# A change to a kernel

A Trainium2 kernel in raw Bass. Each change is traced through the code before it is run; then its result is given, and at the end why.

## The inputs

From the reference program:

~~~python
D_MODEL = 1024
BATCH = 1
SEQ = 256
DEPTH = 1
MEM_LEN = 256
D_MIX = D_MODEL
D_RWKV = D_MIX // 2
D_CONV = D_MIX - D_RWKV
RWKV_HEAD = 64
RWKV_HEADS = D_RWKV // RWKV_HEAD
CONV_WIDTH = 31
DECAY_LORA = 64
AAA_LORA = 64
MV_LORA = 32
GATE_LORA = 128
XA_HEADS = 4
XA_HEAD_DIM = D_MODEL // XA_HEADS
D_FF = -(-8 * D_MODEL // (3 * 256)) * 256
RMS_EPS = 1e-6
LN_EPS = 1e-5
GN_EPS = 64e-5
DECAY_SCALE = math.exp(-0.5)
N_RWKV_COLS = 3 * D_RWKV + DECAY_LORA + AAA_LORA + GATE_LORA
N_IN_FIRST = 2 * D_CONV + N_RWKV_COLS
N_IN_REST = N_IN_FIRST + MV_LORA
DEPTH_2 = 2
N_MIXERS = 2
N_A_LAYERS = (DEPTH_2 + N_MIXERS - 1) // N_MIXERS
N_B_LAYERS = DEPTH_2 // N_MIXERS
ATTN_HEAD_DIM = 128
ATTN_HEADS = D_MODEL // ATTN_HEAD_DIM
MOBA_BLOCK = 256
MOBA_TOPK = 3
Q_CHUNK = 128
ROPE_THETA = 10000.0
SSM_EXPAND = 2
SSM_D_INNER = SSM_EXPAND * D_MODEL
SSM_HEAD_DIM = 64
SSM_HEADS = SSM_D_INNER // SSM_HEAD_DIM
SSM_GROUPS = 8
SSM_HEADS_PER_GROUP = SSM_HEADS // SSM_GROUPS
def setup_inputs(seed=0):
    out = dict(first_inputs(seed))
    for name, value in second_inputs(seed + 1).items():
        if name != "x":
            out[name + "_2"] = value
    return out
def setup_inputs(seed=0):
    import zlib
    import numpy as np
    out = dict(_drawn_inputs(seed))
    spreads = {}
    factors = {'conv_ln_b': 3.551,
     'k_k': 7.281,
     'lnx_b': 4.956,
     'ffn1_norm_2': 3.38,
     'ffn2_norm_2': 3.835,
     'attn_q_norm_2': 8.0,
     'attn_k_norm_2': 8.0,
     'ssm_conv_b_2': 4.496,
     'ssm_norm_2': 8.103}
    for name, (base, spread) in spreads.items():
        noise = np.random.default_rng([zlib.crc32(name.encode()), seed]).standard_normal(out[name].shape)
        drawn = base * np.exp(spread * noise) if base else spread * noise
        out[name] = __import__('jax').numpy.asarray(drawn.astype(out[name].dtype))
    for name, factor in factors.items():
        out[name] = (out[name] * factor).astype(out[name].dtype)
    return out
~~~

## The kernel

This version passes the check below. Parts that the changes do not touch are left out, as marked.

~~~python
import math
from collections import namedtuple
from contextlib import ExitStack
import concourse.bass as bass
from concourse import mybir
F32 = mybir.dt.float32
F32R = mybir.dt.float32r
I32 = mybir.dt.int32
ALU = mybir.AluOpType
ACT = mybir.ActivationFunctionType
AX = mybir.AxisListType
P = 128
T = 256
TT = T // P
D = 1024
KC = D // P
# ... lines 17 to 21 left out
G = 8
# ... lines 23 to 34 left out
NSLOTS = _n
PCOLS = [("gain", 80), ("ssm_norm", 16), ("mu", 14), ("w0", 4), ("a0", 4), ("k_k", 4), ("k_a", 4), ("r_k", 4),
         ("lnx_g", 4), ("lnx_b", 4), ("conv_w", 124), ("conv_b", 4), ("ln_g", 4), ("ln_b", 4),
         ("sconv_w", 128), ("sconv_b", 32), ("wa_up", 512), ("g_up", 512), ("w_dt", 256)]
# ... lines 39 to 45 stand in the diff
        out[name] = (at, width)
        at += width
    return out, at
PAT, NP_ = offsets(PCOLS)
RAT, NR_ = offsets(PROWS)
CAT, NC_ = offsets(CCOLS)
def build_program(nc, W, cols, rows, post_gains, consts, x_in, mem_in, pos_in, out):
    with ExitStack() as ctx:
        def sb(name, words, dt=F32):
            return ctx.enter_context(nc.sbuf_tensor(name, [P, words], dt))
        def sem(name):
            return ctx.enter_context(nc.semaphore(name))
        raw = sb("raw_weights", R * 2048)[:].rearrange("p (h n) -> p h n", n=1024)
        w_hi = sb("w_hi", H * 1024, F32R)[:].rearrange("p (h n) -> p h n", n=1024)
# ... lines 60 to 67 stand in the diff
        sg_t = sb("silu_gate", 1024)
        sg = sg_t[:].rearrange("p (q n) -> p q n", q=2)
        post_gain = sb("post_gain", D)
        ptab = sb("ptab", NP_)
        rtab = sb("rtab", NR_)
        ctab = sb("ctab", NC_)
        small = sb("small", 1400)
# ... lines 75 to 84 stand in the diff
            return ptab[:, at:at + n]
        def row(name):
            at, w = RAT[name]
            return rtab[:, at:at + w]
        def cn(name, i=0, n=None):
            at, w = CAT[name]
            n = w if n is None else n
            return ctab[:, at + i:at + i + n]
        ident = cn("ident")
        used_small = [0]
        def sm(n):
            used_small[0] += n
            assert used_small[0] <= 1400
            return small[:, used_small[0] - n:used_small[0]]
        ssq, ms, std, rstd = sm(4), sm(2), sm(2), sm(2)
        warm = sm(1)
        yssq, yms, ystd, yrstd = sm(4), sm(2), sm(2), sm(2)
        def region(at, words):
            assert at + words <= ARENA, (at, words)
            return arena[:, at:at + words]
        o = 0
        pin_r = region(o, 3598); o += 3598
# ... lines 107 to 109 left out
        Q_r = region(o, 3584); o += 3584
        Q = Q_r.rearrange("p (c t) -> p c t", c=14)
        r_f, k_f, v_f = Q_r[:, 0:1024], Q_r[:, 1024:2048], Q_r[:, 2048:3072]
        conv = region(o, 1024); o += 1024
        usig = conv
        MEM = region(o, 2048).rearrange("p (t d) -> p t d", t=TT)
        glu = region(o, 1024); o += 1024
        decay = region(o, 1024); o += 1024
        a_f = region(o, 1024); o += 1024
        g_f = region(o, 1024); o += 1024
        kk = region(o, 1024); o += 1024
        V_t = region(o, 1024).rearrange("p (t d) -> p t d", t=TT); o += 1024
        K_t = xn_t[:, 0:1024].rearrange("p (t d) -> p t d", t=TT)
        B_t = xn_t[:, 1024:2048].rearrange("p (t d) -> p t d", t=TT)
        kept = [region(o + 512 * i, 512) for i in range(8)]; o += 8 * 512
# ... lines 125 to 129 left out
        Zn = region(o, 1024).rearrange("p (q c v) -> p q c v", q=2, c=4); o += 1024
# ... lines 131 to 134 left out
        tmp = region(o, 1024); o += 1024
# ... lines 136 to 139 left out
        YF = YF_r.rearrange("p (c t) -> p c t", c=KC)
        qT = region(0, 2048).rearrange("p (c t) -> p c t", c=KC)
        kT2 = region(2048, 2048).rearrange("p (c t) -> p c t", c=KC)
        v2 = region(4096, 2048).rearrange("p (t d) -> p t d", t=TT)
        q_r = region(6144, 2048)
        k_r = region(8192, 2048)
        kmT = region(14336, 2048).rearrange("p (c t) -> p c t", c=KC)
        vm = region(16384, 2048).rearrange("p (t d) -> p t d", t=TT)
        prob = region(10240, 2048).rearrange("p (s m) -> p s m", s=8)
        probT = region(12288, 2048).rearrange("p (h k t) -> p h k t", h=4, k=2)
        rt1 = region(14336, 2048)
        rt2 = region(16384, 2048)
        o = 0
        xsT_r = region(o, 4096); o += 4096
        xsT = xsT_r.rearrange("p (c t) -> p c t", c=16)
        y_s = xsT_r.rearrange("p (t d) -> p t d", t=TT)
        bcT = region(o, 4096).rearrange("p (c t) -> p c t", c=16); o += 4096
        xtok_r = region(o, 4096); o += 4096
# ... lines 158 to 164 stand in the diff
        xdt = region(o, 512).rearrange("p (q n) -> p q n", q=2); o += 512
        xdec = region(o, 512).rearrange("p (q n) -> p q n", q=2); o += 512
        stT = region(o, 512).rearrange("p (q n) -> p q n", q=2); o += 512
        dx = region(o, 512).rearrange("p (q n) -> p q n", q=2); o += 512
        junk = region(o, 256); o += 256
        posf, trig, turns = sm(TT), sm(256), sm(256)
        nmax, psum_, rsum = sm(8), sm(8), sm(8)
# ... lines 172 to 183 stand in the diff
                 "kmT_ready vm_ready kkraw_ready kksq_ready kksum_done kkmax_ready bonus_in bonus_sum_done "
                 "ab_ready tok_done tok_ready gram_done gram_ready invq_done invq_ready invx_done inv_ready "
                 "ru_done ru_ready u_done u_ready z_done z_ready yc_done yc_ready ynvar_ready ynstd_ready "
# ... lines 187 to 190 left out
                 "ang_ready trig_ready dt_done dt_abs dt_exp dt_ln aneg dta_ready acs_done acs_ready decay2_done "
                 "conv4_ready xbc_ready z_ready2 sT_done sT_ready g_cb g_lt g_w g_y g_st g_stready g_xdt g_xdec "
                 "g_yev ys_sq ys_ms ys_std ysn_ready ysT_done ysT_ready").split()
        S = namedtuple("Signals", NAMES)(*[sem(n) for n in NAMES])
# ... lines 195 to 197 left out
        def ffn_half(f, kind, b):
            at = {"G": 3 * b - 1 if b else 0, "U": 3 * b if b else 1, "D": 3 * b + 4 if b < NB - 1 else 32}[kind]
# ... lines 200 to 203 left out
        def _(pool):
            tt = nc.gpsimd.tensor_tensor
            c16 = lambda ap: ap.rearrange("p (s t) -> p s t", s=16)
            for k in range(3):
                if k:
                    pool.wait_ge(S.gain_read, k)
                else:
                    pool.wait_ge(S.pin_ready, 1)
                pool.dma_start(post_gain[:], post_gains[k:k + 1, :].broadcast_to([P, D])).then_inc(S.gain_loaded, 16)
                if k == 0:
                    for n in range(7):
# ... lines 215 to 220 left out
                        tt(tshift.rearrange("p (c t) -> p c t", c=2), pin[:, n % 4, :, 0:T], pin[:, n % 4, :, 1:T + 1],
                            ALU.subtract).then_inc(S.diff_ready, 1)
# ... lines 223 to 257 left out
            for n in range(2 * G):
# ... lines 259 to 271 left out
                tt(r4(dx[:, b, :]), r4(xtok[:, t, gs]), b4(row("d_skip")[:, 4 * g:4 * g + 4]), ALU.mult)\
                    .then_inc(S.g_dx, 1)
# ... lines 274 to 278 left out
        def _(sp):
# ... lines 280 to 291 left out
            sp.wait_ge(S.x_part, 36)
# ... lines 293 to 295 left out
        def _(pe):
            mm = nc.tensor.matmul
# ... lines 298 to 307 left out
            def products(out, lhs, rhs, start, stop):
                mm(out, lhs[0], rhs[0], start=start, stop=False)
                mm(out, lhs[0], rhs[1], start=False, stop=False)
                return mm(out, lhs[1], rhs[0], start=False, stop=stop)
            def feat_half(n, bank, j, i=0, normed=None):
                pe.wait_ge(S.lo_ready, LOOP * i + n + 1)
                for c in range(KC):
                    if normed is not None and c % 2 == 0:
                        pe.wait_ge(S.hT_ready, 8 * normed + c + 2)
                    cs = slice(c * P, (c + 1) * P)
# ... lines 318 to 323 left out
            def rows_half(n, hi, lo, bank, start, stop, i=0, last_of_x=False):
                pe.wait_ge(S.lo_ready, LOOP * i + n + 1)
                for t in range(TT):
                    ts = slice(t * P, (t + 1) * P)
# ... lines 328 to 331 left out
                    if last_of_x and t == 0:
                        last.then_inc(S.y_first, 1)
# ... lines 334 to 484 left out
            for g in range(NCK):
# ... lines 486 to 505 left out
                if g < NCK - 1:
                    for c in range(4):
                        cs = slice(c * P, (c + 1) * P)
# ... lines 509 to 560 left out
            pe.wait_ge(S.x_part, 4)
# ... lines 562 to 580 left out
            for q, src in enumerate((q_r, k_r)):
# ... lines 582 to 587 left out
                for h in range(8):
                    for t in range(TT):
                        at = h % 2 * T + t * P
                        last = nc.tensor.transpose(PS[:, 4 + h // 2, at:at + P], s3[:, t, h * P:(h + 1) * P], ident)
# ... lines 592 to 594 left out
            pe.wait_ge(S.rounded_ready, 1)
# ... lines 596 to 604 left out
            norm(8)
            for n in range(16):
                bank = [4, 5, 6, 7][n % 4]
                if n >= 4:
# ... lines 609 to 627 stand in the diff
                        pe.wait_ge(S.xbc_ready, 32)
                    else:
                        pe.wait_ge(S.sT_ready, n - 3)
                    for q in range(4):
                        if n < 8:
                            src = xsT[:, n % 4 * 4 + q, n // 4 * P:(n // 4 + 1) * P]
                        else:
                            src = bcT[:, (n - 8) * 4 + q, 0:P]
# ... lines 636 to 641 stand in the diff
            rows_matrix("z", 0, first=4)
# ... lines 643 to 660 stand in the diff
                g, t, b = n // 2, n % 2, n % 2
                if t == 0:
                    pe.wait_ge(S.g_xdec, g + 1)
                    if g >= 1:
                        pe.wait_ge(S.g_stready, g)
                    mm(PS[:, 6, 0:256], Btok[:, g, :], xdec[:, g % 2, :], start=True, stop=True).then_inc(S.g_st, 1)
                else:
# ... lines 668 to 670 left out
                    mm(PS[:, 7, 0:256], bcT[:, 8 + g, P:T], stT[:, g % 2, :], start=True, stop=True)
# ... lines 672 to 675 left out
                for r in range(4):
                    last = mm(PS[:, 4 + b, r * 64:(r + 1) * 64], Wd[:, b, r, :], xdt[:, b, r * 64:(r + 1) * 64],
# ... lines 678 to 680 left out
            for n in range(2 * G):
                if n + 1 < 2 * G:
                    front(n + 1)
                back(n)
            def out_transposes(n):
                pe.wait_ge(S.ysn_ready, 2 * n + 2)
                for j in range(2):
                    for t in range(TT):
                        c = 2 * n + j
                        last = nc.tensor.transpose(PS[:, n % 4, j * T + t * P:j * T + (t + 1) * P],
                                                   y_s[:, t, c * P:(c + 1) * P], ident)
# ... lines 692 to 694 left out
            for n in range(8):
                pe.wait_ge(S.ysT_ready, 2 * n + 2)
                for j in range(2):
                    c = (2 * n + j) % KC
                    rows_half(2 * (FIRST["ssm_out"] + n) + j, h_hi[:, c, :], h_lo[:, c, :], 4, n == 0 and j == 0,
# ... lines 700 to 705 left out
        def _(act):
            A = nc.scalar.activation
            cursor = [0]
            def split(last, i=0):
                while cursor[0] <= min(last, 2 * NSLOTS - 1):
# ... lines 711 to 715 left out
                    A(w_hi[:, n % H, :], raw[:, n % (2 * R), :], ACT.Copy).then_inc(S.hi_ready, 1)
# ... lines 717 to 722 left out
            def stats(k, src=X, parts=0):
                for t in range(TT):
                    for h in range(2):
                        hs = slice(h * 512, (h + 1) * 512)
                        if parts:
                            act.wait_ge(S.x_part, 4 * (parts - 1) + 2 * t + h + 1)
# ... lines 729 to 740 left out
            def ysquare(k, bank, name, slot):
                for t in range(TT):
                    if t:
                        done(act, name, slot)
                    else:
                        act.wait_ge(S.y_first, k + 1)
# ... lines 747 to 791 left out
            act.dma_start(ctab[:], consts).then_inc(S.consts_loaded, 16)
            act.dma_start(ptab[:], cols).then_inc(S.params_loaded, 16)
            act.dma_start(rtab[:], rows.broadcast_to([P, NR_])).then_inc(S.rows_loaded, 16)
            act.dma_start(pos_i[:], pos_in).then_inc(S.pos_loaded, 16)
            act.wait_ge(S.warm_ready, 1)
# ... lines 797 to 804 left out
            for n in range(11):
# ... lines 806 to 811 left out
                elif n < 9:
                    A(glu[:, (n - 7) * 512:(n - 6) * 512], PS[:, n % 4, :], ACT.Copy).then_inc(S.pin_ready, 1)
# ... lines 814 to 836 left out
                if n == 4:
                    act.wait_ge(S.g_done, 1)
                    A(g_f, PS[:, 6:8, :].rearrange("p a b -> p (a b)"), ACT.Copy).then_inc(S.g_ready, 1)
# ... lines 840 to 844 left out
            for i, (bank, dst, t) in enumerate(((0, V_t, 0), (1, V_t, 1), (2, K_t, 0), (3, K_t, 1),
                                                (6, B_t, 0), (7, B_t, 1))):
                if i % 2 == 0:
                    A(dst[:, t, :], PS[:, bank, :], ACT.Copy).then_inc(S.tok_ready, 1)
            act.wait_ge(S.ang_ready, 1)
            A(trig, trig, ACT.Sin).then_inc(S.trig_ready, 1)
            for lv in range(5):
                for t in range(TT):
                    act.wait_ge(S.invq_done, 2 * lv + t + 1)
                    A(Qis[t], PS[:, 3 * t, :], ACT.Copy).then_inc(S.invq_ready, 1)
            for g in range(NCK):
                t, cp = g // 2, 64 * (g % 2)
                act.wait_ge(S.ru_done, g + 1)
                A(RU[cp:cp + 64, :], PS[cp:cp + 64, 0, :], ACT.Copy).then_inc(S.ru_ready, 1)
                act.wait_ge(S.u_done, g + 1)
                A(U[cp:cp + 64, :], PS[cp:cp + 64, 1, :], ACT.Copy).then_inc(S.u_ready, 1)
                act.wait_ge(S.yc_done, g + 1)
                A(Y[cp:cp + 64, t, :], PS[cp:cp + 64, 2, :], ACT.Copy).then_inc(S.yc_ready, 1)
# ... lines 863 to 865 left out
            for c in range(4):
                A(YF[:, c, :], PS[:, 6 + c // 2, c % 2 * T:(c % 2 + 1) * T], ACT.Silu, bias=pc("ln_b", c),
                  scale=pc("ln_g", c)).then_inc(S.convY_ready, 1)
            act.wait_ge(S.convY_ready, 4)
            A(h_hi[:, 0:4, :], YF[:, 0:4, :], ACT.Copy).then_inc(S.yf_hi, 1)
# ... lines 871 to 873 left out
            for n in range(2):
                cs = slice(4 + 2 * n, 6 + 2 * n)
                act.wait_ge(S.yT_ready, n + 1)
                A(h_hi[:, cs, :], YF[:, cs, :], ACT.Copy).then_inc(S.yf_hi, 1)
# ... lines 878 to 892 left out
            for b in range(4):
                A(vm[:, b // 2, b % 2 * 512:(b % 2 + 1) * 512], PS[:, b, :], ACT.Copy).then_inc(S.vm_ready, 1)
            to_h(2)
            for n in range(4):
                when_done("wq", n)
                A(qT[:, 2 * n:2 * n + 2, :], PS[:, n, :].rearrange("p (c t) -> p c t", c=2), ACT.Copy)\
                    .then_inc(S.qT_ready, 1)
            attention(0, 1.0 / 16, False)
            def outputs(a, first, banks):
                for n in range(banks):
                    act.wait_ge(S.o_done, [0, 4, 6][a] + n + 1)
                    A(h_hi[:, first + 2 * n:first + 2 * n + 2, :], PS[:, n, :].rearrange("p (c t) -> p c t", c=2),
                      ACT.Copy).then_inc(S.o_hi, 1)
# ... lines 906 to 915 left out
            for q, (dst, bank) in enumerate(((q_r, 0), (k_r, 4))):
                when_done("qk"[q], 3)
                for b in range(4):
                    A(dst[:, b * 512:(b + 1) * 512], PS[:, bank + b, :], ACT.Copy).then_inc(S.qk_evac, 1)
# ... lines 920 to 924 left out
            for b in range(4):
                A(v2[:, b // 2, b % 2 * 512:(b % 2 + 1) * 512], PS[:, b, :], ACT.Copy).then_inc(S.v_ready, 1)
            split(2 * FIRST["attn_o"] + 3)
            for q, dst in enumerate((qT, kT2)):
                act.wait_ge(S.qkT_done, q + 1)
                for n in range(4):
                    A(dst[:, 2 * n:2 * n + 2, :], PS[:, 4 + n, :].rearrange("p (c t) -> p c t", c=2), ACT.Copy)\
# ... lines 932 to 946 left out
            for n in range(16):
                when_done("xbc", n)
                if n >= 4:
                    act.wait_ge(S.xbc_ready, 2 * n - 6)
                for j in range(2):
# ... lines 952 to 958 stand in the diff
                    A(aexp, row("a_log"), ACT.Exp).then_inc(S.aneg, 1)
                    act.wait_ge(S.dt_exp, 1)
                    A(dte, dte, ACT.Ln, bias=1.0).then_inc(S.dt_ln, 1)
# ... lines 962 to 971 left out
            def tokens_in(ns):
                for n in ns:
# ... lines 974 to 976 left out
                    else:
                        dst = Btok[:, (n - 8) * 4:(n - 7) * 4, :].rearrange("p g n -> p (g n)")
                    A(dst, PS[:, 4 + n % 4, :], ACT.Copy).then_inc(S.sT_ready, 1)
# ... lines 980 to 985 stand in the diff
            A(eacs, nacs[:, 32:64], ACT.Exp, scale=-1.0).then_inc(S.decay2_done, 1)
            def gated_square(n):
                g, t = n // 2, n % 2
# ... lines 989 to 993 left out
            for n in range(2 * G):
# ... lines 995 to 1003 left out
                if t == 0:
# ... lines 1005 to 1007 left out
                    A(stT[:, g % 2, :], PS[:, 6, 0:256], ACT.Copy).then_inc(S.g_stready, 1)
# ... lines 1009 to 1012 left out
                if n == G + 3:
                    act.wait_ge(S.ys_ms, 1)
                    A(ysstd[:, 0:G], ysms[:, 0:G], ACT.Sqrt).then_inc(S.ys_std, 1)
            for n in range(2 * G - 3, 2 * G):
                gated_square(n)
            split(2 * FIRST["ssm_out"] + 3)
            for c in range(16):
                if c == KC:
                    act.wait_ge(S.ys_ms, 2)
                    A(ysstd[:, G:2 * G], ysms[:, G:2 * G], ACT.Sqrt).then_inc(S.ys_std, 1)
                act.wait_ge(S.ysT_done, c // 2 + 1)
                if c >= KC:
                    split(2 * FIRST["ssm_out"] + c - KC + 4)
                    act.wait_ge(S.half_done, 2 * FIRST["ssm_out"] + c - KC + 1)
                A(h_hi[:, c % KC, :], PS[:, c // 2 % 4, c % 2 * T:(c % 2 + 1) * T], ACT.Copy,
                  scale=pc("ssm_norm", c)).then_inc(S.ysT_hi, 1)
# ... lines 1029 to 1033 left out
        def _(dve):
            v = nc.vector
            steps = [0]
            def step(ins):
                steps[0] += 1
                ins.then_inc(S.dve_step, 1)
                dve.wait_ge(S.dve_step, steps[0])
            cursor = [0]
            def split(last, i=0):
                while cursor[0] <= min(last, 2 * NSLOTS - 1):
                    n = cursor[0]
                    dve.wait_ge(S.hi_ready, LOOP * i + n + 1)
                    v.tensor_tensor(w_lo[:, n % H, :], raw[:, n % (2 * R), :], w_hi[:, n % H, :].bitcast(F32),
                                    ALU.subtract).then_inc(S.lo_ready, 1)
# ... lines 1048 to 1072 left out
            def ynorm(k, bank):
# ... lines 1074 to 1078 left out
                dve.wait_ge(S.gain_loaded, 16 * (k + 1))
# ... lines 1080 to 1084 left out
                for n, (t, hs, b) in enumerate(parts):
                    if n < 3:
                        nxt = scaled(*parts[n + 1])
                        if n == 2:
                            nxt.then_inc(S.gain_read, 1)
                    v.tensor_tensor(X[:, t, hs], X[:, t, hs], xn[:, t, hs], ALU.add).then_inc(S.x_part, 1)
                    dve.wait_ge(S.x_part, 4 * k + n + 1)
            residuals = [0]
            def residual(bank, factor, name, slot):
# ... lines 1094 to 1097 left out
                dve.wait_ge(S.y_first, first_of_n + 1)
                for t in range(TT):
                    if t:
                        done(dve, name, slot)
                    for h in range(2):
                        hs = slice(h * 512, (h + 1) * 512)
                        v.scalar_tensor_tensor(X[:, t, hs], PS[:, bank + 2 * t + h, :], factor, X[:, t, hs],
                                               ALU.mult, ALU.add).then_inc(S.x_part, 1)
                split(2 * (FIRST[name] + slot) + 3)
            def ffn(f):
                def hidden(b, i=0, ii=0):
# ... lines 1109 to 1116 left out
                    v.tensor_tensor(g_lo[:, b % 2, :, :].rearrange("p j t -> p (j t)"), sg[:, b % 2, :],
                                    g_hi[:, b % 2, :, :].rearrange("p j t -> p (j t)").bitcast(F32),
                                    ALU.subtract).then_inc(S.act_ready, 1)
# ... lines 1120 to 1160 left out
            v.memset(warm, 1.0).then_inc(S.warm_ready, 1)
            stats(0)
            split(1)
            dve.wait_ge(S.params_loaded, 16)
# ... lines 1165 to 1172 stand in the diff
                dve.wait_ge(S.diff_ready, 1 + n)
                c = [12, 4, 6, 0, 2, 8, 10][n]
                for j in range(2):
                    last = v.scalar_tensor_tensor(Q[:, c + j, :], tshift[:, j * T:(j + 1) * T], pc("mu", c + j),
# ... lines 1177 to 1189 left out
            for c in range(4):
                last = v.tensor_scalar(tmpb[:, c * T:(c + 1) * T], a_f[:, c * T:(c + 1) * T], -1.0, pc("k_a", c),
# ... lines 1192 to 1195 left out
            for c in range(4):
                cs = slice(c * T, (c + 1) * T)
                last = v.scalar_tensor_tensor(tmpb[:, cs], r_f[:, cs], pc("r_k", c), k_f[:, cs], ALU.mult, ALU.mult)
            last.then_inc(S.bonus_in, 1)
            dve.wait_ge(S.decay_ready, 2)
            for q in range(16):
                last = v.tensor_tensor_scan(Pc[:, q, 1:65], decay[:, q * 64:(q + 1) * 64], cn("zeros"), 1.0,
                                            ALU.mult, ALU.add)
            last.then_inc(S.scan_done, 1)
            for q in range(16):
                qs = slice(q * 64, (q + 1) * 64)
                last = v.tensor_tensor_scan(invP[:, qs], invP[:, qs], cn("zeros"), 1.0, ALU.mult, ALU.add)
# ... lines 1208 to 1238 left out
                    last = v.tensor_scalar(tr[:, s, t, :], cn("inv_freq"), posf[:, t:t + 1], None, ALU.mult)
# ... lines 1240 to 1254 left out
            def tap_steps(n):
                if len(taps) == 124:
                    dve.wait_ge(S.glu_ready, 1)
                for _ in range(min(n, len(taps))):
                    back, c = taps.pop(0)
                    cs = slice(c * T, (c + 1) * T)
# ... lines 1261 to 1271 left out
            for t in range(TT):
# ... lines 1273 to 1278 left out
                v.tensor_tensor(heads(XiT), grams(0, 256), m24(cn("off1T")), ALU.mult)
                v.tensor_tensor(heads(MT), grams(2, 0), m24(cn("s_lt_t")), ALU.mult)
                v.tensor_tensor(heads(RKT), grams(2, 256), m24(cn("s_le_t")), ALU.mult)
                v.tensor_tensor(heads(RBT), grams(6, 0), m24(cn("s_le_t")), ALU.mult).then_inc(S.gram_ready, 1)
                dve.wait_ge(S.gram_ready, t + 1)
                v.tensor_tensor(h8(XiT), h8(XiT), b8(cn("eye64")), ALU.add)
                step(v.tensor_tensor(h8(Xi), h8(NL), b8(cn("off", 0, 64)), ALU.mult))
                v.tensor_tensor(h8(Xi), h8(Xi), b8(cn("eye64")), ALU.add)
                v.tensor_tensor(h8(Loff), h8(NL), b8(cn("off", 64, 64)), ALU.mult).then_inc(S.inv_ready, 1)
            for lv in range(5):
                for t in range(TT):
# ... lines 1290 to 1295 left out
                        last = v.tensor_tensor(h8(Loff), h8(NL), b8(cn("off", (lv + 2) * 64, 64)), ALU.mult)
                    last.then_inc(S.inv_ready, 1)
                    tap_steps(8)
                    if lv == 0 and t == 0:
                        for c in range(4):
                            cs = slice(c * T, (c + 1) * T)
# ... lines 1302 to 1311 left out
            def head_stats(t):
                ts, sq = slice(8 * t, 8 * t + 8), sqr[:, t * 512:(t + 1) * 512].rearrange("p (h d) -> p h d", h=8)
# ... lines 1314 to 1330 left out
            for t in range(TT):
                v.tensor_scalar(tmp[:, t * 512:(t + 1) * 512], PS[:, 4 + t, :], bag[:, 2 * t:2 * t + 1],
                                crstd[:, t:t + 1], ALU.subtract, ALU.mult).then_inc(S.cn_ready, 1)
            def yf_low(n):
                cs = [slice(0, 4), slice(4, 6), slice(6, 8)][n]
# ... lines 1336 to 1367 left out
            def outputs(a, first, banks):
                for n in range(banks):
                    dve.wait_ge(S.o_hi, [0, 4, 6][a] + n + 1)
                    cs = slice(first + 2 * n, first + 2 * n + 2)
                    v.tensor_tensor(h_lo[:, cs, :], PS[:, n, :].rearrange("p (c t) -> p c t", c=2),
                                    h_hi[:, cs, :].bitcast(F32), ALU.subtract).then_inc(S.o_ready, 1)
# ... lines 1374 to 1387 left out
            for q in range(2):
                when_done("qk"[q], 3)
                dve.wait_ge(S.qk_sq, q + 1)
                qs = slice(q * 16, (q + 1) * 16)
                step(v.tensor_reduce(qkms[:, qs], hd(rt1), AX.X, ALU.add))
                v.tensor_scalar(qkms[:, qs], qkms[:, qs], 1.0 / 128, 1e-6, ALU.mult, ALU.add).then_inc(S.qk_ms, 1)
            for q, (src, gain) in enumerate(((q_r, "q_gain"), (k_r, "k_gain"))):
                split(2 * FIRST["v"] + 3 + q)
                dve.wait_ge(S.qk_std, q + 1)
                qs = slice(q * 16, (q + 1) * 16)
                step(v.reciprocal(qkr[:, qs], qkstd[:, qs]))
                step(v.tensor_tensor(hd(src), hd(src), qkr[:, qs].unsqueeze(2).broadcast_to([P, 16, 128]), ALU.mult))
                v.tensor_tensor(hd(src), hd(src), row(gain).unsqueeze(1).broadcast_to([P, 16, 128]), ALU.mult)\
# ... lines 1401 to 1404 left out
                for t in range(TT):
                    cos = tr[:, 1, t, :].unsqueeze(1).broadcast_to([P, 8, 64])
# ... lines 1407 to 1412 left out
                v.tensor_tensor(hs_(src, 0), hs_(rt1, 0), hs_(rt2, 0), ALU.subtract)
# ... lines 1414 to 1423 left out
            norm(7, ("ffn2", 32))
            ffn(3)
            residual(0, 0.5, "ffn3", 32)
# ... lines 1427 to 1450 stand in the diff
                ps = PS[:, 4 + c // 2 % 4, c % 2 * T:(c % 2 + 1) * T]
                dst = ctmp[:, c // 2 % 4, c % 2 * T:(c % 2 + 1) * T]
                for back in (1, 2):
                    step(v.scalar_tensor_tensor(dst[:, back:T], ps[:, 0:T - back], pc("sconv_w", (3 - back) * 32 + c),
# ... lines 1455 to 1464 stand in the diff
            r4 = lambda ap: ap.rearrange("p (r d) -> p r d", r=4)
            b4 = lambda ap: ap.unsqueeze(2).broadcast_to([P, 4, 64])
            def finish(n):
                g, t, b = n // 2, n % 2, n % 2
                gs = slice(g * 256, (g + 1) * 256)
                y = y_s[:, t, gs]
                dve.wait_ge(S.g_y, n + 1)
                dve.wait_ge(S.g_dx, n + 1)
# ... lines 1473 to 1478 left out
            def group_means(half):
                dve.wait_ge(S.ys_sq, G * (half + 1))
                ms_ = ysms[:, G * half:G * (half + 1)]
                v.tensor_scalar(ms_, ms_, 1.0 / 256, 1e-6, ALU.mult, ALU.add).then_inc(S.ys_ms, 1)
            def group_scales(half):
                dve.wait_ge(S.ys_std, half + 1)
                step(v.reciprocal(ysr[:, G * half:G * (half + 1)], ysstd[:, G * half:G * (half + 1)]))
                for n in range(G * half, G * (half + 1)):
                    y = y_s[:, n % 2, n // 2 * 256:(n // 2 + 1) * 256]
                    v.tensor_scalar(y, y, ysr[:, n:n + 1], None, ALU.mult).then_inc(S.ysn_ready, 1)
            for n in range(2 * G):
# ... lines 1490 to 1493 left out
                v.tensor_tensor(Wd[:, b, :, :], LT[:, b, :, :], PS[:, 2 + b, 0:P].unsqueeze(1).broadcast_to([P, 4, P]),
# ... lines 1495 to 1499 left out
                if n == G + 3:
                    group_means(0)
                if n == G + 4:
                    group_scales(0)
            finish(2 * G - 1)
            split(2 * FIRST["ssm_out"] + 3)
            for c in range(16):
                if c == KC:
                    group_means(1)
                    group_scales(1)
                if c >= KC:
                    split(2 * FIRST["ssm_out"] + c - KC + 4)
                dve.wait_ge(S.ysT_hi, c // 2 * 2 + 2)
                v.scalar_tensor_tensor(h_lo[:, c % KC, :], PS[:, c // 2 % 4, c % 2 * T:(c % 2 + 1) * T],
                                       pc("ssm_norm", c), h_hi[:, c % KC, :].bitcast(F32), ALU.mult, ALU.subtract)\
# ... lines 1515 to 1519 left out
def constants():
    import numpy as np
    c = np.zeros((P, NC_), np.float32)
    def put(name, value):
        at, width = CAT[name]
        c[:, at:at + width] = np.asarray(value, np.float32).reshape(P, width)
    i, j = np.arange(P)[:, None], np.arange(P)[None, :]
    s, t = i % CK, np.arange(CK)[None, :]
    put("ident", i == j)
    put("pair", i // HD == j // HD)
    put("ones", np.ones((P, P)))
    put("upper", i <= j)
    put("future", np.where(j < i, -1e30, 0.0))
    put("s_lt_t", s < t)
    put("s_le_t", s <= t)
    put("eye64", s == t)
    def off(a, b, m):
# ... lines 1537 to 1542 stand in the diff
    import numpy as np
    import concourse.bacc as bacc
    from concourse.bass_utils import run_bass_kernel_spmd
    a = {name: np.asarray(value) for name, value in inputs.items()}
    def feat(w):
        n = w.shape[1] // 256
        return w.reshape(KC, P, n, 2, P).transpose(2, 1, 3, 0, 4).reshape(n, P, 2048)
# ... lines 1550 to 1552 left out
    def ffn(gate, up, down):
# ... lines 1554 to 1557 left out
        return np.stack(order + [d[NB - 1]])
    wi = a["w_in_first"]
    w_in = np.concatenate([wi[:, D + 1536:], wi[:, D + 512:D + 1024], wi[:, D:D + 512], wi[:, D + 1024:D + 1536],
# ... lines 1561 to 1564 left out
    parts = {"w_in": feat(w_in), "km": feat(wkv[:, :D]), "vm": rows(wkv[:, D:]), "w_out": rows(a["w_out"][0]),
# ... lines 1566 to 1569 left out
             "z": np.concatenate([rows(win2[:, :1024]), rows(win2[:, 1024:2048])]), "ssm_out": rows(a["ssm_w_out_2"][0]), "ffn4": ffn2(2, 1)}
    W = np.concatenate([parts[name] for name, _ in STREAM])
# ... lines 1572 to 1577 left out
    wa = np.concatenate([a["w_up"][0], a["a_up"][0]], 0)
    wdt = win2[:, 6144:].reshape(KC, P, 32).transpose(1, 0, 2).reshape(P, 256)
    values = {"gain": col(np.concatenate(gains)), "ssm_norm": col(a["ssm_norm_2"][0]), "mu": col(a["mu_first"]),
# ... lines 1581 to 1584 left out
              "sconv_b": col(a["ssm_conv_b_2"][0]), "wa_up": wa, "g_up": a["g_up"][0], "w_dt": wdt}
    cols = np.ascontiguousarray(np.concatenate([values[n] for n, _ in PCOLS], 1))
    rvals = {"q_gain": a["attn_q_norm_2"][0], "k_gain": a["attn_k_norm_2"][0],
             "dt_bias": a["ssm_dt_bias_2"][0], "a_log": a["ssm_a_log_2"][0], "d_skip": a["ssm_d_2"][0]}
    rws = np.concatenate([rvals[n] for n, _ in PROWS])[None, :]
    arrays = {"W": W, "cols": cols, "rows": rws, "post_gains": np.ascontiguousarray(g[1::2]), "consts": constants(),
              "x": np.ascontiguousarray(a["x"][0]),
              "mem": np.ascontiguousarray(a["mem"][0]),
              "pos": np.ascontiguousarray(a["positions_2"][0].reshape(TT, P).T.astype(np.int32))}
# ... lines 1594 to 1599 left out
~~~

## The check

Each version is built for the chip and then run in the instruction-level simulator with its race detector on. The run must end, and the outputs must be finite and agree with the reference within bounds. A version can fail by a data race, a semaphore race, a deadlock, NaN or inf, wrong values, a read of memory that it has not written, or a refusal by the build. The simulator fills memory that was never written with NaN and refuses most reads of bytes that still belong to an earlier tile. The race detector takes semaphore waits and drains, with what follows from them, as order. Queue order serves between TensorE's matmuls and transposes, except in the row-tile case below; on another engine it does not order a compute instruction's write after an earlier compute instruction's read, whatever the distance. It also counts as data races, when nothing orders them, two engines on one PSUM bank and 32-partition quadrant, reads included; two matmuls from different row tiles of one tiling mode into one bank and quadrant; and two Pool instructions in which different Q7 cores both read or both write the same 16 partitions, the cores being counted from each operand's start partition. A wait on an engine's compute instruction covers its earlier compute instructions. Most reads of SBUF or PSUM bytes last written under another tensor's name are refused, padding included.

## Change 1, to the kernel above

~~~diff
--- before.py
+++ after.py
@@ -39,7 +39,7 @@
 PROWS = [("q_gain", 128), ("k_gain", 128), ("dt_bias", 32), ("a_log", 32),
          ("d_skip", 32)]
 CCOLS = [("ident", 128), ("pair", 128), ("ones", 128), ("upper", 128), ("future", 128),
-         ("s_lt_t", 64), ("s_le_t", 64), ("eye64", 64), ("off1T", 64), ("off", 384), ("inv_freq", 64), ("zeros", 64)]
+         ("s_lt_t", 64), ("s_le_t", 64), ("eye64", 64), ("off1T", 64), ("off", 384), ("inv_freq", 64), ("zeros", 64), ("rmask", 4), ("gsel", 8)]
 def offsets(table):
     at, out = 0, {}
     for name, width in table:
@@ -60,8 +60,12 @@
         w_lo = sb("w_lo", H * 1024, F32R)[:].rearrange("p (h n) -> p h n", n=1024)
         h_hi = sb("h_hi", KC * T, F32R)[:].rearrange("p (c t) -> p c t", c=KC)
         h_lo = sb("h_lo", KC * T, F32R)[:].rearrange("p (c t) -> p c t", c=KC)
-        g_hi = sb("g_hi", 1024, F32R)[:].rearrange("p (q j t) -> p q j t", q=2, j=2)
-        g_lo = sb("g_lo", 1024, F32R)[:].rearrange("p (q j t) -> p q j t", q=2, j=2)
+        g_hi_t, g_lo_t = sb("g_hi", 1024, F32R), sb("g_lo", 1024, F32R)
+        g_hi = g_hi_t[:].rearrange("p (q j t) -> p q j t", q=2, j=2)
+        g_lo = g_lo_t[:].rearrange("p (q j t) -> p q j t", q=2, j=2)
+        wdt_hi, wdt_lo = g_hi_t[:, 0:256], g_hi_t[:, 256:512]
+        acs_hi, gsel = g_hi_t[0:64, 512:768], g_hi_t[0:64, 768:776]
+        acs_mov = g_lo_t[0:64, :].rearrange("p (t r l) -> p t r l", t=TT, r=4)
         X = sb("x_resid", TT * D)[:].rearrange("p (t d) -> p t d", t=TT)
         xn_t = sb("x_normed", TT * D)
         xn = xn_t[:].rearrange("p (t d) -> p t d", t=TT)
@@ -75,10 +79,8 @@
         pos_i = sb("pos_i", TT, I32)
         ARENA = 20500
         arena = sb("arena", ARENA)
-        rounded = sb("rounded", 512, F32R)
-        ident_r, future_r, upper_r = [rounded[:, i * P:(i + 1) * P] for i in range(3)]
-        dta_hi = rounded[:, 384:448].rearrange("p (t h) -> p t h", t=TT)
-        dta_lo = rounded[:, 448:512].rearrange("p (t h) -> p t h", t=TT)
+        rounded = sb("rounded", 256, F32R)
+        ident_r, future_r = rounded[:, 0:P], rounded[:, P:2 * P]
         PS = ctx.enter_context(nc.psum_tensor("PS", [P, 8, 512], F32))
         def pc(name, i=0, n=1):
             at = PAT[name][0] + i
@@ -158,7 +160,9 @@
         xtok = xtok_r.rearrange("p (t d) -> p t d", t=TT)
         z_r = region(o, 4096); o += 4096
         z_s = z_r.rearrange("p (t d) -> p t d", t=TT)
-        Btok = region(o, 1024).rearrange("p (g n) -> p g n", g=G); o += 1024
+        Btok_r = region(o, 1024); o += 1024
+        Btok = Btok_r.rearrange("p (g n) -> p g n", g=G)
+        dtT, acs_parts = Btok_r[0:32, 0:T], Btok_r[0:64, T:2 * T]
         ctmp = xn_t[:].rearrange("p (q n) -> p q n", q=4)
         LT = xn_t[:, 0:1024].rearrange("p (q r l) -> p q r l", q=2, r=4)
         Wd = xn_t[:, 1024:2048].rearrange("p (q r l) -> p q r l", q=2, r=4)
@@ -172,12 +176,13 @@
         qkms, qkstd, qkr = sm(32), sm(32), sm(32)
         dta_r, dt_, dte, aexp = sm(64), sm(64), sm(64), sm(32)
         dta = dta_r.rearrange("p (t h) -> p t h", t=TT)
+        dta2 = sm(128).rearrange("p (t h) -> p t h", t=TT)
         nacs, dec0, eacs = sm(64), sm(32), sm(32)
         cvar, cstd, crstd, bst, bag = sm(2), sm(2), sm(2), sm(12), sm(4)
         ymean, ynvar, ynstd, ynrstd = sm(16), sm(16), sm(16), sm(16)
         ysms, ysstd, ysr = sm(16), sm(16), sm(16)
         NAMES = ("half_done hi_ready lo_ready hT_hi g_mult g_hi_ready yf_ready yf_hi o_hi o_ready ysT_hi "
-                 "conv1_ready rounded_ready warm_ready x_part y_first g_dx dsplit_hi gain_loaded gain_read "
+                 "conv1_ready rounded_ready warm_ready x_part y_first g_dx wdt_hi_ready wdt_ready dtT_done dtT_ready acsT_done acs_hi_ready gsel_ready acs_mov_ready gain_loaded gain_read "
                  "params_loaded x_loaded mem_loaded pos_loaded out_stored dve_step ssq_ready ms_ready "
                  "std_ready xn_ready xT_ready hT_ready silu_ready act_ready yssq_ready yms_ready ystd_ready "
                  "pad_ready pin_ready glu_ready q_mixed lora_ready wa_done g_done decay_ready a_ready g_ready "
@@ -609,19 +614,25 @@
                     pe.wait_ge(S.conv4_ready, 2 * (n - 3))
                 feat_slot(2 * (FIRST["xbc"] + n), bank, 0, None if n else 8)
                 if n == 0:
+                    pe.wait_ge(S.wdt_ready, 1)
+                    for c in range(KC):
+                        cs = slice(c * 32, (c + 1) * 32)
+                        last = products(PS[0:32, 3, 0:T], (wdt_hi[:, cs], wdt_lo[:, cs]), (h_hi[:, c, :], h_lo[:, c, :]),
+                                        c == 0, c == KC - 1)
+                    last.then_inc(S.dtT_done, 1)
+                if n == 1:
+                    pe.wait_ge(S.dtT_ready, 1)
                     for t in range(TT):
-                        for c in range(KC):
-                            ts = slice(t * P, (t + 1) * P)
-                            mm(PS[:, t, 0:32], h_hi[:, c, ts].bitcast(F32), pc("w_dt", c * 32, 32), start=c == 0,
-                               stop=False)
-                            last = mm(PS[:, t, 0:32], h_lo[:, c, ts].bitcast(F32), pc("w_dt", c * 32, 32), start=False,
-                                      stop=c == KC - 1)
+                        last = nc.tensor.transpose(PS[:, t, 0:32], dtT[:, t * P:(t + 1) * P], ident[0:32, 0:32])
                     last.then_inc(S.dt_done, 1)
                 if n == 5:
                     pe.wait_ge(S.dta_ready, 1)
                     for t in range(TT):
                         mm(PS[:, 2, t * 32:(t + 1) * 32], cn("upper"), dta[:, t, :], start=True, stop=True)
                     mm(PS[:, 2, 64:96], cn("ones"), dta[:, 0, :], start=True, stop=True).then_inc(S.acs_done, 1)
+                    for t in range(TT):
+                        last = mm(PS[0:64, 3, t * P:(t + 1) * P], dta2[:, t, :], cn("upper"), start=True, stop=True)
+                    last.then_inc(S.acsT_done, 1)
             def to_tokens(ns):
                 for n in ns:
                     if n < 4:
@@ -636,6 +647,7 @@
                         last = nc.tensor.transpose(PS[:, 4 + n % 4, q * P:(q + 1) * P], src, ident)
                     last.then_inc(S.sT_done, 1)
             pe.wait_ge(S.acs_ready, 1)
+            pe.wait_ge(S.acs_mov_ready, 2)
             rows_matrix("z", 0)
             to_tokens(range(4))
             pe.wait_ge(S.z_ready2, 4)
@@ -643,18 +655,15 @@
             to_tokens(range(4, 10))
             pe.wait_ge(S.z_ready2, 8)
             pe.wait_ge(S.sT_ready, 10)
-            pe.wait_ge(S.dsplit_hi, 2)
+            pe.wait_ge(S.acs_mov_ready, 2)
+            pe.wait_ge(S.gsel_ready, 1)
             def front(n):
                 g, t, b = n // 2, n % 2, n % 2
                 if n >= 2:
                     pe.wait_ge(S.g_lt, n - 1)
                     pe.wait_ge(S.g_w, n - 1)
                 mm(PS[:, b, :], ident_r, future_r.unsqueeze(1).broadcast_to([P, 4, P]), start=True, stop=False)
-                for r in range(4):
-                    h = 4 * g + r
-                    for part in (dta_hi, dta_lo):
-                        mm(PS[:, b, r * P:(r + 1) * P], part[:, t, h:h + 1].broadcast_to([P, P]), upper_r,
-                           start=False, stop=r == 3 and part is dta_lo)
+                mm(PS[:, b, :], gsel[:, g:g + 1].broadcast_to([64, P]), acs_mov[:, t, :, :], start=False, stop=True)
                 mm(PS[:, 2 + b, 0:P], bcT[:, g, t * P:(t + 1) * P], bcT[:, 8 + g, t * P:(t + 1) * P],
                    start=True, stop=True).then_inc(S.g_cb, 1)
             def back(n):
@@ -952,7 +961,15 @@
                     c = 2 * n + j
                     A(ctmp[:, n % 4, j * T:(j + 1) * T], PS[:, 4 + n % 4, j * T:(j + 1) * T], ACT.Identity,
                       bias=pc("sconv_b", c), scale=pc("sconv_w", 3 * 32 + c)).then_inc(S.conv1_ready, 1)
-                if n == 1:
+                if n == 0:
+                    A(wdt_hi, pc("w_dt", 0, 256), ACT.Copy).then_inc(S.wdt_hi_ready, 1)
+                    act.wait_ge(S.dtT_done, 1)
+                    A(dtT, PS[0:32, 3, 0:T], ACT.Copy).then_inc(S.dtT_ready, 1)
+                if n == 6:
+                    act.wait_ge(S.acsT_done, 1)
+                    A(acs_hi, PS[0:64, 3, 0:T], ACT.Copy).then_inc(S.acs_hi_ready, 1)
+                    A(gsel, ctab[0:64, CAT["gsel"][0]:CAT["gsel"][0] + 8], ACT.Copy).then_inc(S.gsel_ready, 1)
+                if n == 2:
                     act.wait_ge(S.dt_abs, 1)
                     A(dte, dte, ACT.Exp, scale=-1.0).then_inc(S.dt_exp, 1)
                     act.wait_ge(S.rows_loaded, 16)
@@ -980,6 +997,7 @@
             z_gate(0)
             tokens_in(range(4))
             z_gate(1)
+            act.wait_ge(S.acs_mov_ready, 2)
             tokens_in(range(4, 10))
             act.wait_ge(S.acs_ready, 1)
             A(dec0, dec0, ACT.Exp).then_inc(S.decay2_done, 1)
@@ -1165,8 +1183,7 @@
             to_h(0)
             split(3)
             v.tensor_copy(ident_r, ident)
-            v.tensor_copy(future_r, cn("future"))
-            v.tensor_copy(upper_r, cn("upper")).then_inc(S.rounded_ready, 1)
+            v.tensor_copy(future_r, cn("future")).then_inc(S.rounded_ready, 1)
             v.memset(pin_r[:, 0:2056].rearrange("p (c t) -> p c t", c=8)[:, :, 0:1], 0.0).then_inc(S.pad_ready, 1)
             def shift(n):
                 split(2 * n + 4)
@@ -1427,24 +1444,40 @@
             norm(8, ("ffn3", 32))
             for c in range(32):
                 if c == 2:
+                    dve.wait_ge(S.wdt_hi_ready, 1)
+                    v.tensor_tensor(wdt_lo, pc("w_dt", 0, 256), wdt_hi.bitcast(F32), ALU.subtract).then_inc(S.wdt_ready, 1)
+                if c == 4:
                     dve.wait_ge(S.dt_done, 1)
                     for t in range(TT):
                         last = v.tensor_tensor(dt_[:, t * 32:(t + 1) * 32], PS[:, t, 0:32], row("dt_bias"), ALU.add)
                     step(last)
                     step(v.tensor_scalar(dte, dt_, -1.0, None, ALU.mult))
                     v.tensor_tensor(dte, dte, dt_, ALU.max).then_inc(S.dt_abs, 1)
-                if c == 6:
+                if c == 8:
                     dve.wait_ge(S.dt_ln, 1)
                     step(v.scalar_tensor_tensor(dt_, dt_, 0.0, dte, ALU.max, ALU.add))
                     dve.wait_ge(S.aneg, 1)
                     for t in range(TT):
                         last = v.scalar_tensor_tensor(dta[:, t, :], dt_[:, t * 32:(t + 1) * 32], -1.0, aexp, ALU.mult,
                                                       ALU.mult)
+                    step(last)
+                    for q in range(2):
+                        last = v.tensor_copy(dta2[:, :, q * 32:(q + 1) * 32], dta)
                     last.then_inc(S.dta_ready, 1)
                 if c == 14:
                     dve.wait_ge(S.acs_done, 1)
                     step(v.tensor_scalar(nacs, PS[:, 2, 0:64], -1.0, None, ALU.mult))
                     v.tensor_tensor(dec0, nacs[:, 0:32], PS[:, 2, 64:96], ALU.add).then_inc(S.acs_ready, 1)
+                if c == 18:
+                    dve.wait_ge(S.acs_hi_ready, 1)
+                    v.tensor_copy(acs_parts[0:32, :], acs_hi[0:32, :].bitcast(F32))
+                    step(v.tensor_tensor(acs_parts[32:64, :], PS[32:64, 3, 0:T], acs_hi[32:64, :].bitcast(F32),
+                                         ALU.subtract))
+                    for t in range(TT):
+                        v.tensor_tensor(acs_mov[:, t, :, :],
+                                        acs_parts[:, t * P:(t + 1) * P].unsqueeze(1).broadcast_to([64, 4, P]),
+                                        ctab[0:64, CAT["rmask"][0]:CAT["rmask"][0] + 4].unsqueeze(2)
+                                        .broadcast_to([64, 4, P]), ALU.mult).then_inc(S.acs_mov_ready, 1)
                 if c % 2 == 0:
                     when_done("xbc", c // 2)
                 dve.wait_ge(S.conv1_ready, c // 2 * 2 + 2)
@@ -1455,10 +1488,6 @@
                                                 dst[:, back:T], ALU.mult, ALU.add))
                 v.scalar_tensor_tensor(dst[:, 3:T], ps[:, 0:T - 3], pc("sconv_w", c), dst[:, 3:T], ALU.mult,
                                        ALU.add).then_inc(S.conv4_ready, 1)
-            dve.wait_ge(S.dta_ready, 1)
-            v.tensor_copy(dta_hi, dta).then_inc(S.dsplit_hi, 1)
-            dve.wait_ge(S.dsplit_hi, 1)
-            v.tensor_tensor(dta_lo, dta, dta_hi.bitcast(F32), ALU.subtract).then_inc(S.dsplit_hi, 1)
             split(2 * (FIRST["z"] + 8) - 1)
             dve.wait_ge(S.sT_ready, 10)
             dve.wait_ge(S.decay2_done, 2)
@@ -1537,6 +1566,9 @@
         return (a > b) & (a // (2 * m) == b // (2 * m)) & (a // m != b // m)
     put("off1T", off(t, s, 1))
     put("off", np.stack([off(s, t, 2 ** lv) for lv in range(6)], 1))
+    head = (np.arange(P) % 32)[:, None]
+    put("rmask", (head % 4 == np.arange(4)[None, :]) & (np.arange(P)[:, None] < 64))
+    put("gsel", (head // 4 == np.arange(8)[None, :]) & (np.arange(P)[:, None] < 64))
     put("inv_freq", np.broadcast_to(np.float32(10000.0) ** (-np.arange(64, dtype=np.float32) / np.float32(64)), (P, 64)))
     return c
 def kernel(**inputs):
~~~

### Trace

1. Hunks in order.
 - CCOLS gains `rmask` (4) and `gsel` (8).
 - g_hi and g_lo keep handles; views `wdt_hi` (0:256), `wdt_lo` (256:512), `acs_hi` (partitions 0:64, 512:768) and `gsel` (768:776) lie in g_hi, and `acs_mov` in g_lo.
 - `rounded` shrinks from 512 to 256 words; `upper_r`, `dta_hi`, `dta_lo` go.
 - `dtT` and `acs_parts` alias Btok.
 - `dta2 = sm(128)`; eight semaphores are added and `dsplit_hi` removed.
 - PE: n==0 projects dt transposed into bank 3, n==1 transposes it into banks 0 and 1, n==5 adds a transposed cumulative sum in bank 3; `front` uses one K=64 matmul in place of eight.
 - ACT: copies at n==0 and n==6, exp moved to n==2, one wait before `tokens_in(range(4, 10))`.
 - DVE: blocks at c==2, 4, 8 and 18; the dta split is removed.
 - Constants fill the two masks.

2. Space. Printed `sm` calls: 10+1+10, then 2+256+256, 24, 96, 224, 128 new, 128, 22, 64, 48, which is 1269 against `assert used_small[0] <= 1400`. Any call in left-out lines would add to this. SBUF changes by minus 256 plus 12 words. Semaphores: net plus seven; the name list has roughly ten names a line over some sixteen lines.

3. Does `wdt_hi` overwrite g_hi while `ffn(3)` still reads it? ACT writes it in n==0 after `when_done("xbc", n)`, so after a PE matmul that follows the feed-forward's down matmuls; TensorE completes matmuls in program order. DVE's read of g_hi comes before `S.act_ready`, which the down product needs. DVE writes `wdt_lo` after `wdt_hi_ready`. The reuse is ordered, and disjoint columns hold acs_hi and gsel.

4. Could n==0 deadlock? PE finishes slot xbc 0, then waits `wdt_ready`. ACT does its two conv1 activations, then wdt_hi, then waits `dtT_done`. DVE runs c=0 and c=1 on conv1_ready 2, and at c==2 waits `wdt_hi_ready`, given before ACT blocks. It raises wdt_ready before `when_done("xbc", 1)`, so no split for the next slot stands in the way. PE then raises dtT_done. The circle opens at DVE. The body of `when_done` is left out.

5. Bank 3 at n==0: earlier readers are the residual (DVE) and whatever bank norm(8) uses; slot 0 with `normed` 8 waits hT_ready over all chunks, downstream of both. ACT reads PS[0:32, 3, 0:256] after dtT_done. The next writer is PE n==5, past PE's own `wait_ge(S.dtT_ready, 1)` at n==1. Shapes: lhsT [128,32], rhs [128,256], output [32,256]; w_dt is laid out (p, c, 32), so the slice c*32 is right. Operands are F32R views written by ACT and DVE into an F32R tensor, like w_hi and w_lo.

6. dtT bytes: Btok sits at arena 16384 to 17408, under rt2 and vm of the attentions. Those users precede PE's norm(8) transposes, and ACT writes after xbc 0. All views belong to `arena`, so the name does not change. PE transposes [32,128] against ident[0:32,0:32] to [128,32] in banks 0 and 1, and dt_done follows.

7. The moved dt chain. DVE c==4 waits dt_done (PE n==1, which needs ACT n==0 only). ACT n==2 waits dt_abs from DVE c==4, which needs conv1_ready 4 from n=0 and 1. DVE c==8 waits dt_ln from ACT n==2. PE n==5 waits dta_ready from DVE c==8. Each producer lies earlier than the waiter, so this moves one slot later without a cycle. `step(last)` precedes the copies of dta to dta2, both columns halves are written, and the increment on the second covers the first and dta.

8. n==5: `mm(PS[0:64, 3, ...], dta2[:, t, :], cn("upper"), start=True, stop=True)` for t=0 and 1. The second first_mm clears bits of the bank, not data, and nothing accumulates, so columns 0:128 stay. Rows 0:32 and 32:64 both hold the cumulative sum per head.

9. Bank 3 readers: ACT n==6 after acsT_done reads 0:64; DVE c==18 after acs_hi_ready reads 32:64. They are ordered, so no ACT and DVE overlap. The next PE writer of banks 0 to 3 is `rows_matrix("z", 0)`, behind acs_ready and the new acs_mov_ready 2. Bank 2 is read by DVE at c==14 and covered by acs_ready.

10. DVE c==18 operands: the subtraction has PSUM and SBUF inputs both starting at 32, output at 32. The acs_mov products have two SBUF inputs, both starting at partition 0. The copy to rows 0:32 has no step of its own, but the following `step` waits on a later DVE instruction, which covers it. acs_parts is at Btok columns 256:512, beside dtT. Shapes [64,4,128] agree.

11. Does ACT overwrite acs_parts? tokens_in for n=8 and 9 writes Btok after `act.wait_ge(S.acs_mov_ready, 2)`. That needs DVE c==18, which needs ACT only through n==8; ACT is then past n==15. The dtT bytes were read by PE before sT_done. Closed.

12. `front` arithmetic: row k contributes gsel[k,g]·rmask[k,r]·part[k,l], nonzero where k%32 = 4g+r, once for the high row and once for the low. For n=0: g=0, r=0 takes rows 0 and 32; for n=15: g=7, r=3 takes rows 31 and 63. That equals the old sum, added to future. Stationary [64,128] with step 0, moving [64,4,128], 512 columns, one bank. The K=128 start and the K=64 follow-on are in different tiling modes, with row tile 0 only. The high part survives F32R rounding exactly.

13. Removed waits: `dsplit_hi` gave way to acs_mov_ready and gsel_ready, the bytes front now reads. Front reads g_hi and g_lo until the SSM ends; `ffn(4)` writes them only after its own PE products, later in the queue. ctab is loaded well before ACT's gsel copy, since PE and DVE results feeding ACT already use ident. Whether a left-out line still names upper_r cannot be seen; every printed use is gone. Does float32r allow 64 rows or 32 output columns? The Trainium skill's PSUM page reports float32r matmuls that write quadrants by M, and its tiling text gives no exclusion; the shapes are ordinary.

14. Weighed: no fault was found. The riskiest access is ACT's write of Btok over acs_parts, closed by `act.wait_ge(S.acs_mov_ready, 2)`, followed by bank 3's reuse by z, closed by PE's same wait. The forecast is a pass; the residual risk is in left-out helpers and a builder rule on the narrow float32r shapes.

Verdict before the run: it passes the check (chance of passing: 85 in 100).

### Result

The version passed the check.

## Why change 1 passed

A near version failed with a data race:

~~~text
PsumBankConflict: PSUM bank conflict (core 0): DVE READ(PS) and the earlier PE WRITE(PS) both use PSUM bank 3, partitions 32-63, and nothing orders them: the earlier instruction is PE instruction #8846 and engine DVE is only synchronized with PE instructions through #8823.
Prior Instruction I-6854 :  PE Matmult out=[dt.float32@PS_set+1536:[[4096, 128], [1, 512]]] in=[dt.float32r@w_lo_set+3584:[[4096, 128], [1, 512]], dt.float32r@h_hi_set+384:[[2048, 128], [1, 128]]] start_tensor_calc=False stop_tensor_calc=False tile_size=(128, 128) tile_position=(0, 0) 
[cut]
~~~

From that version to this one:

~~~diff
--- before.py
+++ after.py
@@ -648,4 +648,5 @@
                     last.then_inc(S.sT_done, 1)
             pe.wait_ge(S.acs_ready, 1)
+            pe.wait_ge(S.acs_mov_ready, 2)
             rows_matrix("z", 0)
             to_tokens(range(4))
@@ -1468,4 +1469,14 @@
                     step(v.tensor_scalar(nacs, PS[:, 2, 0:64], -1.0, None, ALU.mult))
                     v.tensor_tensor(dec0, nacs[:, 0:32], PS[:, 2, 64:96], ALU.add).then_inc(S.acs_ready, 1)
+                if c == 18:
+                    dve.wait_ge(S.acs_hi_ready, 1)
+                    v.tensor_copy(acs_parts[0:32, :], acs_hi[0:32, :].bitcast(F32))
+                    step(v.tensor_tensor(acs_parts[32:64, :], PS[32:64, 3, 0:T], acs_hi[32:64, :].bitcast(F32),
+                                         ALU.subtract))
+                    for t in range(TT):
+                        v.tensor_tensor(acs_mov[:, t, :, :],
+                                        acs_parts[:, t * P:(t + 1) * P].unsqueeze(1).broadcast_to([64, 4, P]),
+                                        ctab[0:64, CAT["rmask"][0]:CAT["rmask"][0] + 4].unsqueeze(2)
+                                        .broadcast_to([64, 4, P]), ALU.mult).then_inc(S.acs_mov_ready, 1)
                 if c % 2 == 0:
                     when_done("xbc", c // 2)
@@ -1478,11 +1489,4 @@
                 v.scalar_tensor_tensor(dst[:, 3:T], ps[:, 0:T - 3], pc("sconv_w", c), dst[:, 3:T], ALU.mult,
                                        ALU.add).then_inc(S.conv4_ready, 1)
-            dve.wait_ge(S.acs_hi_ready, 1)
-            v.tensor_copy(acs_parts[0:32, :], acs_hi[0:32, :].bitcast(F32))
-            step(v.tensor_tensor(acs_parts[32:64, :], PS[32:64, 3, 0:T], acs_hi[32:64, :].bitcast(F32), ALU.subtract))
-            for t in range(TT):
-                v.tensor_tensor(acs_mov[:, t, :, :], acs_parts[:, t * P:(t + 1) * P].unsqueeze(1).broadcast_to([64, 4, P]),
-                                ctab[0:64, CAT["rmask"][0]:CAT["rmask"][0] + 4].unsqueeze(2).broadcast_to([64, 4, P]),
-                                ALU.mult).then_inc(S.acs_mov_ready, 1)
             split(2 * (FIRST["z"] + 8) - 1)
             dve.wait_ge(S.sT_ready, 10)
~~~

The place most easily broken is PSUM bank 3. At `n == 5` PE writes the transposed cumulative sum to `PS[0:64, 3, ...]`. ACT reads it at `n == 6`, and DVE reads `PS[32:64, 3, 0:T]` at `c == 18`. PE's next writer of that bank is `rows_matrix("z", 0)`. `pe.wait_ge(S.acs_mov_ready, 2)` in front of it orders it: both increments follow the DVE subtraction, which `step` completes first. With the block at `c == 18`, PE's `conv4_ready` waits in the xbc loop cover that read too, since they need later DVE instructions.

The near version lacked that wait and ran the block after the convolution loop. `pe.wait_ge(S.acs_ready, 1)` covered DVE's reads up to `c == 14`, those of bank 2 among them, but not the later read of bank 3, and `front`'s `acs_mov_ready` wait comes after z. The message names the pair: a DVE read and PE instruction #8846 on bank 3, partitions 32-63, with DVE synchronized only through #8823. The PE output begins at 1536, which is 3 × 512, and spans 512 columns; its inputs are `w_lo` and `h_hi`, so it is likely a z matmul.

The rule, in the check's text and the Trainium skill's PSUM page, is that two engines on one bank and quadrant need an order. Moving the block to `c == 18` runs it earlier. Whether the wait alone, with the block left after the loop, would pass is not run.

On a chip. No chip run of this version is shown, and a pass in the simulator leaves that open.

The trace in hindsight. The forecast was right. Step 9 decided it: it found bank 3's readers, its next writer and the new `acs_mov_ready` wait. Step 14 ranked the Btok write as riskier, but the near run broke on bank 3. Step 7 is false in "PE n==1, which needs ACT n==0 only": PE also waits on DVE, for `wdt_ready` from `c == 2` and for `lo_ready` in `feat_half`. The order it concludes still holds. The pass settles for the simulator the doubts on the float32r shapes, on left-out uses of `upper_r` and on the `sm` total, where step 2's 1269 recounts correctly. Step 4 leaned on the left-out `when_done`, step 5 on the left-out bank use of `norm(8)`.

To carry over. When a change adds a second reader of a PSUM bank, check that the bank's next TensorE writer waits on a semaphore raised after that last read, not on one raised by an earlier read of another bank.
